# A change to a kernel

A Trainium2 kernel in Tile. Each change is traced through the code before it is run; then its result is given, and at the end why.

## The inputs

From the reference program:

~~~python
D_MODEL = 1024
BATCH = 1
SEQ = 2048
DEPTH = 1
DEC_BATCH = 1
DEC_SEQ = 1024
PAST_LEN = 128
CONV_WIDTH = 512
CONV_KERNEL = 31
N_HEADS = 4
HEAD_DIM = 64
V_DIM = 2 * HEAD_DIM
ATTN_WIDTH = N_HEADS * V_DIM
QK_WIDTH = N_HEADS * 2 * HEAD_DIM
ROPE_THETA = 10000.0
Q_BLOCK = 128
ALPHA = (2.0 * DEPTH) ** 0.25
BETA = (8.0 * DEPTH) ** -0.25
LN_EPS = 1e-5
SPLIT_SIZES = (CONV_WIDTH, CONV_WIDTH, CONV_WIDTH,
               QK_WIDTH, QK_WIDTH, ATTN_WIDTH,
               ATTN_WIDTH,
               D_MODEL, D_MODEL)
IN_WIDTH = sum(SPLIT_SIZES)
SPLIT_POINTS = tuple(int(v) for v in np.cumsum(SPLIT_SIZES)[:-1])
kernel_name = "hybrid_conformer_diffattn_encoder"
_first_inputs = setup_inputs
_narrow_inputs = setup_inputs
~~~

The reference program's inputs, by name, type and shape:

~~~text
x_prompt: float32 [1, 2048, 1024]
x_sample: float32 [1, 1024, 1024]
w_in: float32 [1, 1024, 5632]
b_in: float32 [1, 5632]
conv_dw: float32 [1, 31, 512]
conv_dw_b: float32 [1, 512]
conv_ln_g: float32 [1, 512]
conv_ln_b: float32 [1, 512]
w_conv_proj: float32 [1, 512, 1024]
b_conv_proj: float32 [1, 1024]
lam_q1: float32 [1, 64]
lam_k1: float32 [1, 64]
lam_q2: float32 [1, 64]
lam_k2: float32 [1, 64]
subln_g: float32 [1, 128]
w_attn_o: float32 [1, 512, 1024]
w_out: float32 [1, 1024, 1024]
b_out: float32 [1, 1024]
ln_g: float32 [1, 1024]
ln_b: float32 [1, 1024]
~~~

## The kernel

This version passes the check below.

~~~python
import math
from collections import defaultdict
from contextlib import ExitStack
import numpy as np
import concourse.bass as bass
import concourse.tile as tile
from concourse import mybir
from concourse._compat import with_exitstack
F32 = mybir.dt.float32
F32R = mybir.dt.float32r
AF = mybir.ActivationFunctionType
ALU = mybir.AluOpType
PSUM = bass.MemoryType.PSUM
DRAM = bass.MemoryType.DRAM
P = 128
DM = 1024
KT = DM // P
CW = 512
CT = CW // P
TAPS = 31
HALO = (TAPS - 1) // 2
NH = 4
HD = 64
TB = 1024
LENS = (2048, 1024)
LAM_INIT = 0.8 - 0.6 * math.exp(-0.3 * 0)
ALPHA = 2.0 ** 0.25
EPS = 1e-5
SCALE = 1.0 / math.sqrt(HD)
KAPPA = 2.0 ** -11
LAGS = (6, 4)
NE = 8
NST = NH * sum(LENS) // P
ROOT_MAX = 1.8446742e19
GLU_A, GLU_B, CGATE, Q, K, V, AGATE, MCONV, MATTN = 0, 2, 4, 6, 8, 10, 12, 14, 18
@with_exitstack
def encoder_kernel(ctx: ExitStack, tc: tile.TileContext, t: dict):
    nc = tc.nc
    const = ctx.enter_context(tc.tile_pool(name="const", bufs=1))
    dram = ctx.enter_context(tc.tile_pool(name="dram", bufs=1, space=DRAM))
    def cload(name, shape, src=None):
        s = const.tile(shape, F32, name=name)
        nc.sync.dma_start(s, t[name] if src is None else src)
        return s
    bin_sb = cload("b_in_cols", [P, 44])
    dw_sb = cload("conv_dw", [P, CT, TAPS])
    cvec = cload("conv_vecs", [P, 3, CT])
    bcp = cload("b_conv_proj", [P, KT])
    subg = cload("subln_g", [P, 1])
    ident = cload("ident", [P, P])
    lamv = cload("lam", [P, 4, HD], bass.AP(
        tensor=t["lam"].tensor, offset=t["lam"].offset, ap=[[0, P], [HD, 4], [1, HD]]))
    ones_c = const.tile([P, P], F32, name="ones_c")
    nc.vector.memset(ones_c, 1.0 / CW)
    ones1 = const.tile([P, P], F32, name="ones1")
    nc.vector.memset(ones1, 1.0)
    ones_r = const.tile([P, P], F32R, name="ones_r")
    nc.vector.tensor_copy(ones_r, ones1)
    eps_t = const.tile([P, 1], F32, name="eps_t")
    nc.vector.memset(eps_t, EPS)
    zeros = const.tile([P, HALO], F32, name="zeros")
    nc.vector.memset(zeros, 0.0)
    lprod = const.tile([P, 2, HD], F32, name="lprod")
    nc.vector.tensor_mul(lprod, lamv[:, 0:4:2, :], lamv[:, 1:4:2, :])
    lsum = const.tile([P, 2], F32, name="lsum")
    nc.vector.reduce_sum(lsum, lprod, axis=mybir.AxisListType.X)
    nc.vector.tensor_scalar_min(lsum, lsum, 85.0)
    lexp = const.tile([P, 2], F32, name="lexp")
    nc.scalar.activation(lexp, lsum, AF.Exp)
    neglam = const.tile([P, 1], F32, name="neglam")
    nc.vector.tensor_sub(neglam, lexp[:, 1:2], lexp[:, 0:1])
    nc.vector.tensor_scalar_add(neglam, neglam, -LAM_INIT)
    nc.vector.tensor_scalar(neglam, neglam, 1e30, -1e30, op0=ALU.min, op1=ALU.max)
    lscale = const.tile([P, 1], F32, name="lscale")
    nc.vector.tensor_scalar(lscale, neglam, -1.0, 1.0, op0=ALU.mult, op1=ALU.max)
    nc.vector.tensor_max(lscale, lscale, neglam)
    nc.vector.reciprocal(lscale, lscale)
    kscale = const.tile([P, 1], F32, name="kscale")
    nc.vector.tensor_scalar_mul(kscale, lscale, KAPPA)
    thr = const.tile([P, 1], F32, name="thr")
    nc.vector.tensor_scalar_mul(thr, lscale, ROOT_MAX)
    nc.vector.tensor_mul(thr, thr, thr)
    epsl = const.tile([P, 1], F32, name="epsl")
    nc.vector.tensor_scalar_mul(epsl, lscale, math.sqrt(EPS))
    nc.vector.tensor_mul(epsl, epsl, epsl)
    nc.vector.tensor_scalar_max(epsl, epsl, 1e-35)
    gsub = const.tile([P, 1], F32, name="gsub")
    nc.vector.tensor_scalar_mul(gsub, subg, 1.0 - LAM_INIT)
    qd, kd, vd, sd, ud, cgd, agd, mcd, mad, ogd = ([] for _ in range(10))
    for g, L in enumerate(LENS):
        qd.append([dram.tile([2, P, L], F32, name=f"qd{g}_{h}") for h in range(NH)])
        kd.append([dram.tile([2, P, L], F32, name=f"kd{g}_{h}") for h in range(NH)])
        vd.append(dram.tile([2, L // P, P, CW], F32, name=f"vd{g}"))
        sd.append([dram.tile([P, L], F32, name=f"sd{g}_{i}") for i in range(CT)])
        ud.append([dram.tile([P, L + 2 * HALO], F32, name=f"ud{g}_{i}") for i in range(CT)])
        cgd.append([dram.tile([P, L], F32, name=f"cgd{g}_{i}") for i in range(CT)])
        agd.append([dram.tile([P, L], F32, name=f"agd{g}_{i}") for i in range(CT)])
        mcd.append([dram.tile([P, L], F32, name=f"mcd{g}_{i}") for i in range(KT)])
        mad.append([dram.tile([P, L], F32, name=f"mad{g}_{i}") for i in range(KT)])
        ogd.append([dram.tile([P, L], F32, name=f"ogd{g}_{i}") for i in range(NH)])
    def split(pool, tag, src, shape, bufs, lo_engine=None):
        hi = pool.tile(shape, F32R, name=tag + "h", bufs=bufs)
        lo = pool.tile(shape, F32R, name=tag + "l", bufs=bufs)
        nc.scalar.activation(hi, src, AF.Copy)
        (lo_engine or nc.vector).tensor_sub(lo, src, hi.bitcast(F32))
        return hi, lo
    def mm3(ps, a, b, first, last):
        (ah, al), (bh, bl) = a, b
        nc.tensor.matmul(ps, ah, bh, start=first, stop=False)
        nc.tensor.matmul(ps, al, bh, start=False, stop=False)
        nc.tensor.matmul(ps, ah, bl, start=False, stop=last)
    with ExitStack() as st:
        pool = lambda **k: st.enter_context(tc.tile_pool(reuse_waits="tile", **k))
        xp = pool(name="a_x", bufs=9)
        wp = pool(name="a_w", bufs=2)
        ev = pool(name="a_ev", bufs=2)
        psA = pool(name="a_ps", bufs=7, space=PSUM)
        psB = pool(name="a_ps2", bufs=1, space=PSUM)
        bv = ev.tile([P, CW], F32, name="bv", bufs=1)
        nc.sync.dma_start(bv, bass.AP(tensor=t["b_v"].tensor, offset=t["b_v"].offset, ap=[[0, P], [1, CW]]))
        def load_raw(src):
            raw = ev.tile([P, TB], F32, name="raw", bufs=4)
            nc.sync.dma_start(raw, src)
            return raw
        def load_w(c):
            hi = wp.tile([P, KT, 256], F32R, name="wh")
            lo = wp.tile([P, KT, 256], F32R, name="wl")
            for i in range(2):
                raw = load_raw(t["w_in"][c, :, 4 * i:4 * i + 4])
                ph, pl = hi[:, 4 * i:4 * i + 4], lo[:, 4 * i:4 * i + 4]
                raw = raw.rearrange("p (k f) -> p k f", f=256)
                nc.scalar.activation(ph, raw, AF.Copy)
                nc.gpsimd.tensor_sub(pl, raw, ph.bitcast(F32))
            return hi, lo
        def conv_chunk(g, n):
            t0 = n * 512
            acc = ev.tile([P, CT, 512], F32, name="acc", bufs=1)
            us = []
            for c in range(CT):
                u = ev.tile([P, 512 + 2 * HALO], F32, name="uc", bufs=3)
                nc.sync.dma_start(u, ud[g][c][:, t0:t0 + 512 + 2 * HALO])
                for k in range(TAPS):
                    src = u[:, k:k + 512]
                    if k == 0:
                        nc.vector.tensor_scalar(acc[:, c], src, dw_sb[:, c, 0:1], cvec[:, 0, c:c + 1],
                                                op0=ALU.mult, op1=ALU.add)
                    else:
                        nc.vector.scalar_tensor_tensor(acc[:, c], src, dw_sb[:, c, k:k + 1], acc[:, c],
                                                       op0=ALU.mult, op1=ALU.add)
                    yield
            sm = ev.tile([P, 512], F32, name="cvtmp", bufs=4)
            nc.gpsimd.tensor_add(sm, acc[:, 0], acc[:, 1])
            sm2 = ev.tile([P, 512], F32, name="cvtmp", bufs=4)
            nc.gpsimd.tensor_add(sm2, acc[:, 2], acc[:, 3])
            nc.gpsimd.tensor_add(sm, sm, sm2)
            yield
            mean = psB.tile([P, 512], F32, name="psB")
            nc.tensor.matmul(mean, ones_c, sm, start=True, stop=True)
            for c in range(CT):
                nc.vector.tensor_sub(acc[:, c], acc[:, c], mean)
                yield
            for c in range(CT):
                s = ev.tile([P, 512], F32, name="cvsq", bufs=2)
                nc.scalar.activation(s, acc[:, c], AF.Square)
                if c == 0:
                    q2 = s
                else:
                    nc.gpsimd.tensor_add(s, q2, s)
                    q2 = s
            yield
            var = psB.tile([P, 512], F32, name="psB")
            nc.tensor.matmul(var, ones_c, q2, start=True, stop=True)
            sd_ = ev.tile([P, 512], F32, name="cvtmp", bufs=4)
            nc.scalar.activation(sd_, var, AF.Sqrt, bias=eps_t)
            rs = ev.tile([P, 512], F32, name="cvtmp", bufs=4)
            nc.vector.reciprocal(rs, sd_)
            for _ in range(5):
                yield
            for c in range(CT):
                nc.vector.tensor_mul(acc[:, c], acc[:, c], rs)
                sg = ev.tile([P, 512], F32, name="cvsq", bufs=2)
                nc.scalar.activation(sg, acc[:, c], AF.Sigmoid, bias=cvec[:, 2, c:c + 1], scale=cvec[:, 1, c:c + 1])
                nc.vector.tensor_scalar(acc[:, c], acc[:, c], cvec[:, 1, c:c + 1], cvec[:, 2, c:c + 1],
                                        op0=ALU.mult, op1=ALU.add)
                nc.gpsimd.tensor_mul(acc[:, c], acc[:, c], sg)
                nc.sync.dma_start(sd[g][c][:, t0:t0 + 512], acc[:, c])
                yield
        convs = []
        def pump(n):
            while n and convs:
                if next(convs[0], "end") == "end":
                    convs.pop(0)
                else:
                    n -= 1
        order = []
        for i in range(2):
            order += [GLU_B + i, GLU_A + i]
        order += [K, K + 1, Q, Q + 1, V, V + 1, CGATE, CGATE + 1, AGATE, AGATE + 1]
        order += list(range(MCONV, MCONV + 4)) + list(range(MATTN, MATTN + 4))
        def etile(name="ev", shape=(P, 512), bufs=9, dt=F32):
            return ev.tile(list(shape), dt, name=name, bufs=bufs)
        def esplit(src):
            hi, lo = etile(dt=F32R), etile(dt=F32R)
            nc.scalar.activation(hi, src, AF.Copy)
            nc.vector.tensor_sub(lo, src, hi.bitcast(F32))
            return hi.bitcast(F32), lo.bitcast(F32)
        class Block:
            pass
        def evac(B, c, j, n, ps):
            g, f = B.g, 2 * c + j
            bias = bin_sb[:, f:f + 1]
            r0 = n * 512
            t0 = B.b * TB + r0
            if c in (GLU_B, GLU_B + 1):
                s = etile("glub", bufs=4)
                nc.scalar.activation(s, ps, AF.Sigmoid, bias=bias)
                B.glub[j, n] = s
            elif c in (GLU_A, GLU_A + 1):
                s = B.glub[j, n]
                nc.vector.scalar_tensor_tensor(s, ps, bias, s, op0=ALU.add, op1=ALU.mult)
                nc.sync.dma_start(ud[g][2 * (c - GLU_A) + j][:, HALO + t0:HALO + t0 + 512], s)
            elif c in (CGATE, CGATE + 1, AGATE, AGATE + 1):
                s, s2 = etile(), etile()
                nc.scalar.activation(s, ps, AF.Sigmoid, bias=bias)
                nc.vector.scalar_tensor_tensor(s2, ps, bias, s, op0=ALU.add, op1=ALU.mult)
                dst = cgd if c < AGATE else agd
                i = 2 * (c - (CGATE if c < AGATE else AGATE)) + j
                nc.sync.dma_start(dst[g][i][:, t0:t0 + 512], s2)
            elif c >= MCONV:
                s = etile()
                nc.scalar.activation(s, ps, AF.Sigmoid, bias=bias)
                dst, i = (mcd, 2 * (c - MCONV) + j) if c < MATTN else (mad, 2 * (c - MATTN) + j)
                nc.sync.dma_start(dst[g][i][:, t0:t0 + 512], s)
            else:
                h = 2 * (c - (Q if c < K else K)) + j
                q, sw, qc = etile(), etile(), etile()
                nc.scalar.activation(q, ps, AF.Identity, bias=bias)
                nc.vector.scalar_tensor_tensor(qc, ps, bias, B.cos[:, r0:r0 + 512], op0=ALU.add, op1=ALU.mult)
                for a in range(4):
                    d = a ^ 1
                    nc.sync.dma_start(sw[d * 32:(d + 1) * 32], q[a * 32:(a + 1) * 32])
                nc.gpsimd.tensor_mul(sw, sw, B.sin[:, r0:r0 + 512])
                nc.gpsimd.tensor_add(qc, qc, sw)
                qh, ql = esplit(qc)
                dst = qd if c < K else kd
                nc.sync.dma_start(dst[g][h][0, :, t0:t0 + 512], qh)
                nc.sync.dma_start(dst[g][h][1, :, t0:t0 + 512], ql)
        def evac_v(B, c, tt, ps):
            o = (c - V) * 256
            vt, vh, vl = (etile("v", (P, 256), 6, d) for d in (F32, F32R, F32R))
            nc.vector.tensor_add(vt, ps, bv[:, o:o + 256])
            nc.scalar.activation(vh, vt, AF.Copy)
            nc.vector.tensor_sub(vl, vt, vh.bitcast(F32))
            nc.sync.dma_start(vd[B.g][0, B.b * 8 + tt, :, o:o + 256], vh.bitcast(F32))
            nc.sync.dma_start(vd[B.g][1, B.b * 8 + tt, :, o:o + 256], vl.bitcast(F32))
        def load_x(bi, k, raw):
            hi = xp.tile([P, TB], F32R, name="xh")
            lo = xp.tile([P, TB], F32R, name="xl")
            nc.scalar.activation(hi, raw, AF.Copy)
            nc.vector.tensor_sub(lo, raw, hi.bitcast(F32))
            return hi, lo
        def start_block(bi):
            B = Block()
            B.bi, (B.g, B.b) = bi, blocks[bi]
            B.xs, B.glub = [], {}
            L = LENS[B.g]
            p0 = B.b * TB
            B.cos, B.sin = etile("cos", (P, TB), 1), etile("sin", (P, TB), 1)
            nc.sync.dma_start(B.cos, t["cos"][:, p0:p0 + TB])
            nc.sync.dma_start(B.sin, t["sin"][:, p0:p0 + TB])
            if B.b == 0:
                for c in range(CT):
                    nc.sync.dma_start(ud[B.g][c][:, 0:HALO], zeros)
                    nc.sync.dma_start(ud[B.g][c][:, HALO + L:], zeros)
            return B
        blocks = [(0, 0), (0, 1), (1, 0)]
        seq = [(bi, c) for bi in range(len(blocks)) for c in order]
        B = start_block(0)
        ws = [load_w(seq[0][1])]
        for k in range(KT):
            B.xs.append(load_x(0, k, load_raw(t["xT"][0, :, k, :])))
        for si, (bi, c) in enumerate(seq):
            w = ws.pop(0)
            last, first = c == order[-1], c == order[0]
            if si + 1 < len(seq):
                ws.append(load_w(seq[si + 1][1]))
            rate = 3 if bi == 0 else 5
            mm = lambda ps, j, n, k: mm3(ps, [wx[:, k, j * P:(j + 1) * P] for wx in w],
                                         [xx[:, n * 512:(n + 1) * 512] for xx in B.xs[k]], k == 0, k == KT - 1)
            jn = [(j, n) for j in range(2) for n in range(2)]
            if c in (V, V + 1):
                for tt in range(TB // P):
                    ps = psA.tile([P, 512], F32, name="psA")
                    for k in range(KT):
                        mm3(ps[:, :256], [xx[:, tt * P:(tt + 1) * P] for xx in B.xs[k]],
                            [wx[:, k] for wx in w], k == 0, k == KT - 1)
                    evac_v(B, c, tt, ps[:, :256])
                    pump(rate // 2)
            elif last or first:
                nxt = []
                raws = [load_raw(t["xT"][bi + 1, :, k, :]) for k in range(2)] if last and bi + 1 < len(blocks) else []
                pss = {x: psA.tile([P, 512], F32, name="psA") for x in jn}
                for k in range(KT):
                    for j, n in jn:
                        mm(pss[j, n], j, n, k)
                    if raws:
                        nxt.append(load_x(bi + 1, k, raws[k]))
                        if k + 2 < KT:
                            raws.append(load_raw(t["xT"][bi + 1, :, k + 2, :]))
                for j, n in jn:
                    evac(B, c, j, n, pss[j, n])
                pump(4 * rate)
                if nxt:
                    B = start_block(bi + 1)
                    B.xs = nxt
            else:
                for j, n in jn:
                    ps = psA.tile([P, 512], F32, name="psA")
                    for k in range(KT):
                        mm(ps, j, n, k)
                    evac(B, c, j, n, ps)
                    pump(rate)
            if c == GLU_A + 1:
                todo = [0, 1] if B.g else ([0] if B.b == 0 else [1, 2, 3])
                convs += [conv_chunk(B.g, n) for n in todo]
        pump(10 ** 6)
    stats = const.tile([P, 2, NST], F32, name="stats")
    col0 = [h * LENS[0] // P for h in range(NH)], [NH * LENS[0] // P + h * LENS[1] // P for h in range(NH)]
    with ExitStack() as st:
        pool = lambda **k: st.enter_context(tc.tile_pool(reuse_waits="tile", **k))
        kvp = pool(name="b_kv", bufs=2)
        ep = pool(name="b_e", bufs=NE)
        ap_ = pool(name="b_at", bufs=3)
        sm = pool(name="b_sm", bufs=4)
        psS = pool(name="b_s", bufs=2, space=PSUM)
        psT = pool(name="b_t", bufs=2, space=PSUM)
        psO = pool(name="b_o", bufs=2, space=PSUM)
        def load_kv(g, h):
            L = LENS[g]
            km, vv = [], []
            for c in range(2):
                kk = kvp.tile([P, 2048], F32R, name="km", bufs=4)
                for i in range(2):
                    nc.sync.dma_start(kk.bitcast(F32)[i * HD:(i + 1) * HD, :L], kd[g][h][i, c * HD:(c + 1) * HD, :])
                km.append(kk)
            for i in range(2):
                vx = kvp.tile([P, 16, P], F32R, name="vv", bufs=4)
                nc.sync.dma_start(vx.bitcast(F32)[:, :L // P, :],
                                  vd[g][i, :, :, h * P:(h + 1) * P].rearrange("t p e -> p t e"))
                vv.append(vx)
            return km, vv
        class Pair:
            def __init__(self, g, h, qp):
                self.g, self.h, self.qp, self.L = g, h, qp, LENS[g]
                self.steps, self.lag = self.L // 256, LAGS[g]
                self.at, self.e, self.mx = 10 ** 6, {}, {}
                self.col = col0[g][h] + 2 * qp
            def load(self, kv):
                self.km, self.vv = kv
                self.qt = []
                for c in range(2):
                    for i in range(2):
                        qq = kvp.tile([P, 256], F32R, name=f"qq{c}{i}", bufs=2)
                        for r in range(2):
                            nc.sync.dma_start(qq.bitcast(F32)[r * HD:(r + 1) * HD, :],
                                              qd[self.g][self.h][i, c * HD:(c + 1) * HD, self.qp * 256:self.qp * 256 + 256])
                        self.qt.append(qq)
        def score(p, j, c, hf):
            if hf == 0:
                p.e[j, c] = ep.tile([P, 2048], F32, name="e")
                p.mx[j, c] = sm.tile([P, 2], F32, name="mx")
            mx = p.mx[j, c]
            s = psS.tile([P, 1024], F32, name="s")
            for n in range(2):
                k0 = hf * 1024 + n * 512
                for i in range(2):
                    nc.tensor.matmul(s[:, n * 512:(n + 1) * 512], p.qt[2 * c + i][:, j * P:(j + 1) * P],
                                     p.km[c][:, k0:k0 + 512], start=i == 0, stop=i == 1)
            nc.vector.tensor_scalar(p.e[j, c][:, hf * 1024:(hf + 1) * 1024], s, -SCALE,
                                    mx[:, hf - 1:hf] if hf else None, op0=ALU.mult, op1=ALU.min,
                                    accum_out=mx[:, hf:hf + 1])
        def soften(p, j, c):
            nh = p.L // 1024
            e = p.e[j, c][:, :p.L]
            if c == 0:
                sc = stats[:, 1, p.col + j:p.col + j + 1]
            else:
                sc = sm.tile([P, 1], F32, name="ssum")
            nc.scalar.activation(e, e, AF.Exp, bias=p.mx[j, c][:, nh - 1:nh], scale=-1.0, accum_out=sc)
            return sc
        def combine(p, j, sc):
            e, e0 = p.e[j, 1][:, :p.L], p.e[j, 0][:, :p.L]
            cc = sm.tile([P, 1], F32, name="cc")
            nc.vector.reciprocal(cc, sc)
            nc.gpsimd.tensor_mul(cc, cc, stats[:, 1, p.col + j:p.col + j + 1])
            nc.gpsimd.tensor_scalar(e, e, cc, neglam, op0=ALU.mult, op1=ALU.mult)
            nc.gpsimd.tensor_add(e0, e0, e)
        def turn(p, kg):
            tp = psT.tile([P, 2, 256], F32, name="tp")
            for i in range(2):
                for j in range(2):
                    kt = kg * 2 + i
                    nc.tensor.transpose(tp[:, i, j * P:(j + 1) * P], p.e[j, 0][:, kt * P:(kt + 1) * P], ident)
            ah = ap_.tile([P, 2, 256], F32R, name="ah")
            nc.scalar.activation(ah, tp, AF.Copy)
            return tp, ah
        def rest(tp, ah):
            al = ap_.tile([P, 2, 256], F32R, name="al")
            nc.vector.tensor_sub(al, tp, ah.bitcast(F32))
            return al
        def product(p, kg, ah, al):
            if kg == 0:
                p.ops = psO.tile([P, 512], F32, name="ops")
            for i in range(2):
                kt = kg * 2 + i
                mm3(p.ops[:, :256], (p.vv[0][:, kt], p.vv[1][:, kt]), (ah[:, i], al[:, i]), kt == 0, kt == p.L // P - 1)
        def squares(p):
            ot = sm.tile([P, 256], F32, name="ot", bufs=2)
            nc.scalar.activation(ot, p.ops[:, :256], AF.Copy)
            nc.sync.dma_start(ogd[p.g][p.h][:, p.qp * 256:p.qp * 256 + 256], ot)
            sq = sm.tile([P, 256], F32, name="sq", bufs=2)
            nc.scalar.activation(sq, ot, AF.Square, scale=kscale)
            return sq
        def sums(p, sq):
            for j in range(2):
                nc.tensor.matmul(p.ops[:, 256 + j:257 + j], sq[:, j * P:(j + 1) * P], ones1[:, 0:1], start=True, stop=True)
            nc.vector.tensor_copy(stats[:, 0, p.col:p.col + 2], p.ops[:, 256:258])
        pairs = [Pair(g, h, qp) for g in range(2) for h in range(NH) for qp in range(LENS[g] // 256)]
        todo, ready = [], []
        for p in pairs:
            todo += [(p, j, c, hf) for j in range(2) for c in range(2) for hf in range(p.L // 1024)]
            ready += [(p, i) for i in range(p.steps)]
        eng = mybir.EngineType
        with tc.manual_schedule(engines={eng.PE, eng.DVE, eng.Activation, eng.Pool}):
            now, kv, before, live = 0, {}, None, [0]
            pairs[0].load(load_kv(0, 0))
            for x in pairs[:1]:
                kv[x.g, x.h] = (x.km, x.vv)
            early, mid, late = defaultdict(list), defaultdict(list), defaultdict(list)
            while todo or ready or before or max(late, default=0) > now:
                now += 1
                for f in early.pop(now, ()):
                    f()
                if todo and (todo[0][3] or live[0] < NE):
                    p, j, c, hf = todo.pop(0)
                    live[0] += hf == 0
                    if (j, c, hf) == (0, 0, 0):
                        nxt = pairs.index(p) + 1
                        if nxt < len(pairs):
                            x = pairs[nxt]
                            if (x.g, x.h) not in kv:
                                kv[x.g, x.h] = load_kv(x.g, x.h)
                            x.load(kv[x.g, x.h])
                    score(p, j, c, hf)
                    if (j, c, hf) == (1, 1, p.L // 1024 - 1):
                        p.at = now + p.lag
                    if hf == p.L // 1024 - 1:
                        def f(p=p, j=j, c=c, now=now):
                            sc = soften(p, j, c)
                            if c == 1:
                                def f():
                                    combine(p, j, sc)
                                    live[0] -= 1
                                early[now + 2].append(f)
                        mid[now + 1].append(f)
                for again in range(2):
                    cur = None
                    if ready and ready[0][0].at + ready[0][1] <= now:
                        w, kg = ready.pop(0)
                        cur = w, kg, *turn(w, kg)
                        live[0] -= kg == w.steps - 1 and 2
                    if not again:
                        for f in mid.pop(now, ()):
                            f()
                    if before:
                        product(*before)
                        w, kg = before[:2]
                        if kg == w.steps - 1:
                            sq = squares(w)
                            late[now + 1].append(lambda w=w, sq=sq: sums(w, sq))
                    before = cur and (cur[0], cur[1], cur[3], rest(*cur[2:]))
                    if not (ready and ready[0][0].at + ready[0][1] < now):
                        break
                for f in late.pop(now, ()):
                    f()
    s0, s1 = stats[:, 0], stats[:, 1]
    nc.vector.reciprocal(s1, s1)
    for _ in range(2):
        nc.vector.scalar_tensor_tensor(s0, s1, 1.0 / KAPPA, s0, op0=ALU.mult, op1=ALU.mult)
    rr = const.tile([P, NST], F32, name="rr")
    nc.vector.tensor_scalar(rr, s0, 1.0 / P, epsl, op0=ALU.mult, op1=ALU.add)
    nc.vector.reciprocal(rr, rr)
    nc.vector.tensor_scalar(s0, s0, thr, lscale, op0=ALU.is_le, op1=ALU.mult)
    nc.vector.tensor_mul(s1, s1, s0)
    nc.scalar.activation(rr, rr, AF.Sqrt)
    nc.vector.tensor_mul(rr, rr, s1)
    rrh = const.tile([P, NST], F32R, name="rrh")
    nc.vector.tensor_copy(rrh, rr)
    nc.vector.tensor_sub(rr, rr, rrh.bitcast(F32))
    with ExitStack() as st:
        wr = st.enter_context(tc.tile_pool(name="c_w", bufs=1))
        io = st.enter_context(tc.tile_pool(name="c_io", bufs=2))
        mp = st.enter_context(tc.tile_pool(name="c_m", bufs=1))
        psY = st.enter_context(tc.tile_pool(name="c_y", bufs=4, space=PSUM))
        psZ = st.enter_context(tc.tile_pool(name="c_z", bufs=4, space=PSUM))
        def load_res(name, nk):
            hi = wr.tile([P, nk, DM], F32R, name=name + "_h")
            lo = wr.tile([P, nk, DM], F32R, name=name + "_l")
            for k in range(nk):
                raw = io.tile([P, DM], F32, name="xr", bufs=5)
                nc.sync.dma_start(raw, t[name][:, k, :])
                nc.scalar.activation(hi[:, k], raw, AF.Copy)
                nc.gpsimd.tensor_sub(lo[:, k], raw, hi[:, k].bitcast(F32))
            return hi, lo
        def bload(name):
            s = wr.tile([P, DM], F32, name=name + "_b")
            nc.sync.dma_start(s, bass.AP(tensor=t[name].tensor, offset=t[name].offset, ap=[[0, P], [1, DM]]))
            return s
        wc = load_res("w_conv_proj", CT)
        wo = load_res("w_attn_o", NH)
        bo, lg, lb = bload("b_out"), bload("ln_g"), bload("ln_b")
        for g, L in enumerate(LENS):
            for b in range(L // 512):
                t0 = b * 512
                uh, og = [], []
                for i in range(CT):
                    for d1, d2, dst, tg in ((sd, cgd, uh, "u"), (ogd, agd, og, "o")):
                        x1 = io.tile([P, 512], F32, name="x1")
                        nc.sync.dma_start(x1, d1[g][i][:, t0:t0 + 512])
                        x2 = io.tile([P, 512], F32, name="x2")
                        nc.sync.dma_start(x2, d2[g][i][:, t0:t0 + 512])
                        if tg == "u":
                            nc.vector.tensor_mul(x1, x1, x2)
                        else:
                            rb = psZ.tile([P, 512], F32, name="z")
                            for n, r in enumerate((rrh.bitcast(F32), rr)):
                                dg = io.tile([P, 4, P], F32R, name="dg")
                                for j in range(4):
                                    qi = col0[g][i] + 4 * b + j
                                    nc.gpsimd.tensor_scalar(dg[:, j], ident, r[:, qi:qi + 1], 0.0, op0=ALU.mult, op1=ALU.add)
                                nc.tensor.matmul(rb, ones_r, dg.rearrange("p a b -> p (a b)"), start=n == 0, stop=n == 1)
                            nc.vector.scalar_tensor_tensor(x1, x1, gsub, x2, op0=ALU.mult, op1=ALU.mult)
                            nc.vector.tensor_mul(x1, x1, rb)
                        dst.append(split(mp, tg, x1, [P, 512], 4))
                mg = []
                for f in range(KT):
                    yc = psY.tile([P, 512], F32, name="y")
                    for k in range(CT):
                        mm3(yc, (wc[0][:, k, f * P:(f + 1) * P], wc[1][:, k, f * P:(f + 1) * P]), uh[k],
                            k == 0, k == CT - 1)
                    ya = psY.tile([P, 512], F32, name="y")
                    for k in range(NH):
                        mm3(ya, (wo[0][:, k, f * P:(f + 1) * P], wo[1][:, k, f * P:(f + 1) * P]), og[k],
                            k == 0, k == NH - 1)
                    mc = io.tile([P, 512], F32, name="mc")
                    nc.sync.dma_start(mc, mcd[g][f][:, t0:t0 + 512])
                    ma = io.tile([P, 512], F32, name="ma")
                    nc.sync.dma_start(ma, mad[g][f][:, t0:t0 + 512])
                    nc.vector.scalar_tensor_tensor(mc, yc, bcp[:, f:f + 1], mc, op0=ALU.add, op1=ALU.mult)
                    nc.vector.tensor_mul(ma, ya, ma)
                    nc.gpsimd.tensor_add(mc, mc, ma)
                    mg.append(split(mp, "m", mc, [P, 512], KT + 1))
                xrs, bsts = [], []
                for tt in range(4):
                    r0 = (0 if g == 0 else LENS[0]) + t0 + tt * P
                    xr = io.tile([P, DM], F32, name="xr", bufs=5)
                    nc.sync.dma_start(xr, t["x"][r0:r0 + P, :])
                    nc.vector.scalar_tensor_tensor(xr, xr, ALPHA, bo, op0=ALU.mult, op1=ALU.add)
                    xrs.append(xr)
                    bsts.append(io.tile([P, 2, 6], F32, name="bst", bufs=5))
                for n in range(2):
                    zs = [psZ.tile([P, 512], F32, name="z") for _ in range(4)]
                    for k in range(KT):
                        raw = io.tile([P, 512], F32, name="zraw")
                        nc.sync.dma_start(raw, t["w_out"][:, k, n * 512:(n + 1) * 512])
                        wzt = split(io, "z", raw, [P, 512], 3, nc.gpsimd)
                        mh, ml = mg[k]
                        for tt in range(4):
                            mm3(zs[tt], (mh[:, tt * P:(tt + 1) * P], ml[:, tt * P:(tt + 1) * P]), wzt, k == 0, k == KT - 1)
                    for tt in range(4):
                        xr = xrs[tt]
                        nc.vector.tensor_add(xr[:, n * 512:(n + 1) * 512], xr[:, n * 512:(n + 1) * 512], zs[tt])
                        nc.vector.bn_stats(bsts[tt][:, n], xr[:, n * 512:(n + 1) * 512])
                for tt in range(4):
                    xr, bst = xrs[tt], bsts[tt]
                    mv = io.tile([P, 4], F32, name="mv")
                    nc.vector.bn_aggr(mv[:, 0:2], bst)
                    nc.scalar.activation(mv[:, 2:3], mv[:, 1:2], AF.Sqrt, bias=eps_t)
                    nc.vector.reciprocal(mv[:, 2:3], mv[:, 2:3])
                    nc.vector.scalar_tensor_tensor(mv[:, 3:4], mv[:, 0:1], -1.0, mv[:, 2:3], op0=ALU.mult, op1=ALU.mult)
                    nc.scalar.activation(xr, xr, AF.Identity, bias=mv[:, 3:4], scale=mv[:, 2:3])
                    nc.vector.tensor_mul(xr, xr, lg)
                    nc.vector.tensor_add(xr, xr, lb)
                    nc.sync.dma_start(t["y"][g][t0 + tt * P:t0 + (tt + 1) * P, :], xr)
def _rope_tables():
    pos = np.arange(2048, dtype=np.float32)
    inv = (np.float32(1.0) / np.power(np.float32(10000.0), np.arange(0, HD, 2, dtype=np.float32) / np.float32(HD)))
    ang = (pos[None, :] * inv.astype(np.float32)[:, None]).astype(np.float32)
    c, s = np.cos(ang), np.sin(ang)
    cos = np.concatenate([c, c, c, c], axis=0)
    sin = np.concatenate([-s, s, -s, s], axis=0)
    return np.ascontiguousarray(cos, np.float32), np.ascontiguousarray(sin, np.float32)
def kernel(x_prompt, x_sample, w_in, b_in, conv_dw, conv_dw_b, conv_ln_g, conv_ln_b, w_conv_proj, b_conv_proj,
           lam_q1, lam_k1, lam_q2, lam_k2, subln_g, w_attn_o, w_out, b_out, ln_g, ln_b):
    import concourse.bacc as _bacc
    from concourse.bass_utils import run_bass_kernel_spmd as _run
    f = lambda a: np.ascontiguousarray(np.asarray(a))
    x = np.concatenate([f(x_prompt)[0], f(x_sample)[0]], axis=0)
    cos, sin = _rope_tables()
    cols = lambda v: v.reshape(-1, P).T
    host = {
        "xT": x.reshape(3, TB, KT, P).transpose(0, 3, 2, 1),
        "x": x,
        "w_in": f(w_in)[0].reshape(KT, P, 22, 256).transpose(2, 1, 0, 3),
        "b_in_cols": cols(f(b_in)[0]),
        "b_v": f(b_in)[0][2560:3072].reshape(1, CW),
        "conv_dw": f(conv_dw)[0].T.reshape(CT, P, TAPS).transpose(1, 0, 2),
        "conv_vecs": np.stack([cols(f(v)[0]) for v in (conv_dw_b, conv_ln_g, conv_ln_b)], axis=1),
        "w_conv_proj": f(w_conv_proj)[0].reshape(CT, P, DM).transpose(1, 0, 2),
        "b_conv_proj": cols(f(b_conv_proj)[0]),
        "lam": np.concatenate([f(lam_q1), f(lam_k1), f(lam_q2), f(lam_k2)], axis=0).reshape(1, 4, HD),
        "subln_g": f(subln_g)[0].reshape(P, 1),
        "w_attn_o": f(w_attn_o)[0].reshape(NH, P, DM).transpose(1, 0, 2),
        "w_out": f(w_out)[0].reshape(KT, P, DM).transpose(1, 0, 2),
        "b_out": f(b_out), "ln_g": f(ln_g), "ln_b": f(ln_b),
        "cos": cos, "sin": sin, "ident": np.eye(P, dtype=np.float32),
    }
    nc = _bacc.Bacc("TRN2", target_bir_lowering=False, num_devices=1)
    arrays, t = {}, {}
    for name, a in host.items():
        a = np.ascontiguousarray(a)
        arrays["in_" + name] = a
        t[name] = nc.dram_tensor("in_" + name, a.shape, mybir.dt.from_np(a.dtype), kind="ExternalInput").ap()
    t["y"] = [nc.dram_tensor(f"out_{g}", (L, DM), F32, kind="ExternalOutput").ap() for g, L in enumerate(LENS)]
    with tile.TileContext(nc) as tc:
        encoder_kernel(tc, t)
    r = _run(nc, [arrays], core_ids=[0])
    return tuple(r.results[0][f"out_{g}"].reshape(1, L, DM) for g, L in enumerate(LENS))
~~~

## The check

Each version is built for the chip and then run in the instruction-level simulator with its race detector on. The run must end, and the outputs must be finite and agree with the reference within bounds. A version can fail by a data race, a semaphore race, a deadlock, NaN or inf, wrong values, a read of memory that it has not written, or a refusal by the build. The simulator fills memory that was never written with NaN and refuses most reads of bytes that still belong to an earlier tile. Tile gives a tile its slot at its first write; tiles of one tag take their slots in the order in which the code first writes them, while other ready work may be reordered; a deadlock over slots is found when the kernel is built. The race detector takes semaphore waits and drains, with what follows from them, as order. Queue order serves between TensorE's matmuls and transposes, except in the row-tile case below; on another engine it does not order a compute instruction's write after an earlier compute instruction's read, whatever the distance. It also counts as data races, when nothing orders them, two engines on one PSUM bank and 32-partition quadrant, reads included; two matmuls from different row tiles of one tiling mode into one bank and quadrant; and two Pool instructions in which different Q7 cores both read or both write the same 16 partitions, the cores being counted from each operand's start partition. A wait on an engine's compute instruction covers its earlier compute instructions. Most reads of SBUF or PSUM bytes last written under another tensor's name are refused, padding included.

## Change 1, to the kernel above

~~~diff
--- before.py
+++ after.py
@@ -28,7 +28,7 @@
 EPS = 1e-5
 SCALE = 1.0 / math.sqrt(HD)
 KAPPA = 2.0 ** -11
-LAGS = (6, 4)
+LAGS = (7, 5)
 NE = 8
 NST = NH * sum(LENS) // P
 ROOT_MAX = 1.8446742e19
@@ -367,7 +367,9 @@
                         self.qt.append(qq)
         def score(p, j, c, hf):
             if hf == 0:
-                p.e[j, c] = ep.tile([P, 2048], F32, name="e")
+                if c == 0 or p.L == 2048:
+                    p.tile = ep.tile([P, 2048], F32, name="e")
+                p.e[j, c] = p.tile[:, c * p.L % 2048:][:, :p.L]
                 p.mx[j, c] = sm.tile([P, 2], F32, name="mx")
             mx = p.mx[j, c]
             s = psS.tile([P, 1024], F32, name="s")
@@ -381,7 +383,7 @@
                                     accum_out=mx[:, hf:hf + 1])
         def soften(p, j, c):
             nh = p.L // 1024
-            e = p.e[j, c][:, :p.L]
+            e = p.e[j, c]
             if c == 0:
                 sc = stats[:, 1, p.col + j:p.col + j + 1]
             else:
@@ -389,7 +391,7 @@
             nc.scalar.activation(e, e, AF.Exp, bias=p.mx[j, c][:, nh - 1:nh], scale=-1.0, accum_out=sc)
             return sc
         def combine(p, j, sc):
-            e, e0 = p.e[j, 1][:, :p.L], p.e[j, 0][:, :p.L]
+            e, e0 = p.e[j, 1], p.e[j, 0]
             cc = sm.tile([P, 1], F32, name="cc")
             nc.vector.reciprocal(cc, sc)
             nc.gpsimd.tensor_mul(cc, cc, stats[:, 1, p.col + j:p.col + j + 1])
@@ -443,7 +445,7 @@
                     f()
                 if todo and (todo[0][3] or live[0] < NE):
                     p, j, c, hf = todo.pop(0)
-                    live[0] += hf == 0
+                    live[0] += hf == 0 and (c == 0 or p.L == 2048)
                     if (j, c, hf) == (0, 0, 0):
                         nxt = pairs.index(p) + 1
                         if nxt < len(pairs):
@@ -460,8 +462,8 @@
                             if c == 1:
                                 def f():
                                     combine(p, j, sc)
-                                    live[0] -= 1
-                                early[now + 2].append(f)
+                                    live[0] -= p.L == 2048
+                                late[now + 2].append(f)
                         mid[now + 1].append(f)
                 for again in range(2):
                     cur = None
@@ -476,8 +478,10 @@
                         product(*before)
                         w, kg = before[:2]
                         if kg == w.steps - 1:
-                            sq = squares(w)
-                            late[now + 1].append(lambda w=w, sq=sq: sums(w, sq))
+                            def f(w=w, now=now):
+                                sq = squares(w)
+                                late[now + 2].append(lambda: sums(w, sq))
+                            mid[now + 1].append(f)
                     before = cur and (cur[0], cur[1], cur[3], rest(*cur[2:]))
                     if not (ready and ready[0][0].at + ready[0][1] < now):
                         break
@@ -532,7 +536,7 @@
                         if tg == "u":
                             nc.vector.tensor_mul(x1, x1, x2)
                         else:
-                            rb = psZ.tile([P, 512], F32, name="z")
+                            rb = psY.tile([P, 512], F32, name="y")
                             for n, r in enumerate((rrh.bitcast(F32), rr)):
                                 dg = io.tile([P, 4, P], F32R, name="dg")
                                 for j in range(4):
~~~

### Trace

1. The diff, hunk by hunk.
 - `LAGS` goes from (6, 4) to (7, 5); it feeds `p.at`.
 - `score`: for L = 1024, one `"e"` tile (2048 fp32) holds c = 0 and c = 1 as two halves. `p.e[j, c]` becomes a slice.
 - `soften` and `combine` use these slices directly.
 - `live[0]` is raised once per tile: every c for L = 2048, only c = 0 for L = 1024.
 - `combine` moves from `early[now + 2]` to `late[now + 2]` and releases one tile only for L = 2048.
 - `squares` moves from directly after the last product to `mid[now + 1]`; `sums` moves to `late[now + 2]`.
 - Phase C: `rb` moves from tag `"z"` in `psZ` to tag `"y"` in `psY`.

2. Slices. `c * p.L % 2048` is `(c * p.L) % 2048`. L = 2048 gives 0 for both c, then `[:, :2048]`. L = 1024 gives 0 and 1024, then 1024 columns each, ending at 2048. `todo` runs (0,0),(0,1),(1,0),(1,1) in (j, c), so `p.tile` at c = 1 is the tile made one entry earlier with the same j. The L = 1024 write uses hf = 0, columns 0 to 1024 of the slice. Every byte that `soften`, `combine` and `turn` read has been written.

3. Tile count. L = 2048: four raises per pair, two lowered by `combine`, two by the last turn. L = 1024: two raises, two lowered by the last turn, which emits the last reads of both c = 0 halves; both `combine` calls come earlier. The sum is zero per pair.

4. Is `combine` still ahead of its readers? With the last score of a pair at T, `soften` runs in `mid[T+1]` and `combine` in `late[T+2]`. The first turn is at T+7 or T+5 at the earliest. The order holds. `ssum` has 4 buffers and lives about one trip; `mx` has 4 and lives until `soften`. Neither runs out.

5. Can `psO` (2 banks) deadlock with `sums` one trip later? The tight place is the change of g, where turns catch up two per trip. Let T = 0 be the last score of the last L = 2048 pair, P0. Its turns are at 7 to 14. P1 scores in trips 1 to 4 and is due at 9; P2 scores 5 to 8, due 13; P3 scores 9 to 12, due 17.
 Live count: 5 after trip 0, 6 at trip 1, 5 after `combine` at 2, 6 at 3, 7 at 5, 5 after the previous pair's last turn at 6, 6 at 7, 7 at 9, 8 at 11. P4 is held at 13 and 14 and starts at 15.
 Products: P0's last in the second pass of 14, `sums` in `late[16]`. P1's first at 15 and last at 16, `sums` in `late[18]`. P2's first at 17, after P0's `sums`. P2's last at 18, `sums` in `late[20]`. P3's first at 19, after P1's `sums` at 18. P3 k2 is due at 19, which is not less than 19, so the catch-up ends. Two `ops` tiles at most are open, so no cycle.

6. PSUM bank of `ops`. `sums` issues `start=True` into columns 256 and 257 of the bank that holds the product. As the Trainium skill's PSUM page has it, such a matmul clears written-bits of the bank and not the data; the product group is finished and `squares` has been issued as a reader in an earlier trip. The Tile dependency on the bank covers ScalarE against TensorE.

7. Does every deferred function get called? The old last product put an entry into `late[now + 1]`, and the loop runs on `while todo or ready or before or max(late, default=0) > now`. The new line is `mid[now + 1].append(f)`. The condition does not look at `mid`. For a middle pair, `todo`, `ready` or `before` keeps the loop going, so `mid.pop(now, ())` meets it in the next trip.

8. The last pair is g = 1, h = 3, qp = 3. Let its last score be at S, so `at` = S + 5.
 - Turns k = 0..3 are at S+5 to S+8 when not overdue. In trip S+8 `before` becomes k = 3 and `ready` is empty.
 - Trip S+9: `todo` and `ready` are empty, `before` is set, so the loop enters. `cur` is None. `mid.pop(S+9)` runs before the product and finds nothing for this pair. `product(*before)` runs, kg = 3 equals `steps - 1`, and `mid[S+10].append(f)` is made. Then `before = cur and (...)` is None.
 - `late` at that point: the final `combine` was at `late[S+2]`, already popped. The preceding pair's last product was four trips earlier, at S+5, so its `sums` was in `late[S+7]`, popped. `late` is empty, and `0 > S+9` is false. The loop ends.
 So `squares` and `sums` of the last pair are never emitted.

9. Could some backlog rescue it? A `late` key above the final product's trip X requires the preceding pair's last product at X−1 or later. Four products separate them at no more than two per trip, so that trip is at most X−2 and its key at most X, which is not greater than X. The loss occurs on every schedule, since the Python loop is fixed at build time.

10. What goes missing. `squares` is the only writer of `ogd[1][3][:, 768:1024]`. `sums` is the only writer of `stats[:, 0, p.col:p.col + 2]`; `col0[1][3]` is 64 + 24 = 88, plus 6 gives columns 94 and 95 of 96. No memset covers `stats`. `stats[:, 1]` columns are written by `soften`.

11. Who reads them. `nc.vector.reciprocal(s1, s1)` is complete. Then `scalar_tensor_tensor(s0, s1, 1.0 / KAPPA, s0, ...)` reads all 96 columns of `stats[:, 0]`, of which 94 and 95 were never written. Later `d1[g][i][:, t0:t0 + 512]` with g = 1, i = 3, t0 = 512 reads the unwritten part of `ogd[1][3]`. Either read is of memory that the kernel has not written.

12. Phase C `rb`. `psY` and `psZ` have 4 one-bank buffers each, 8 in all, unchanged. `rb` is read by `tensor_mul(x1, x1, rb)` before any `yc` or `ya` of that block is written, and depends on none of them. The operand remains a [P, 512] fp32 PSUM tile; the VectorE op has one PSUM input. Closed.

13. Weighing. The slices, live count, `psO` rotation and `rb` move hold. The certain fault is the exit condition that ignores `mid`: the last pair's `squares` and `sums` are dropped. The first thing met should be the VectorE read of `stats[:, 0]` columns 94 and 95, never written. The forecast is a failure by a read of unwritten memory.

Verdict before the run: it reads memory that it has not written, or goes out of bounds (chance of passing: 3 in 100).

### Result

The version read memory that it had not written, or went out of bounds.

~~~text
RuntimeError: Attempt to read data for sbuf tensor stats_11188 (id: 1072) accessed memory that's partially uninitialized
~~~

## Trying a fix

Steps 7 to 11 found it. `stats` in the message is the tile whose columns 94 and 95 of `stats[:, 0]` stay unwritten, because `mid[now + 1].append(f)` is not seen by the `while` condition. "partially uninitialized" fits 94 written columns of 96. The condition has to count pending `mid` entries too.

~~~diff
--- before.py
+++ after.py
@@ -440,5 +440,5 @@
                 kv[x.g, x.h] = (x.km, x.vv)
             early, mid, late = defaultdict(list), defaultdict(list), defaultdict(list)
-            while todo or ready or before or max(late, default=0) > now:
+            while todo or ready or before or max(*mid, *late, 0, 0) > now:
                 now += 1
                 for f in early.pop(now, ()):
~~~

After the last product in trip S+9, the key S+10 in `mid` keeps the loop going. `squares` is issued there and puts `sums` at `late[S+11]`, which admits one more trip. Columns 94 and 95 and the tail of `ogd[1][3]` are then written. No tile is added beyond those of every earlier pair, and `psO` is free at the end. The remaining risk is a fault in phase B or C that the read hid; the traced counts make that unlikely. Chance of passing: 90 in 100.

The patched version passed the check.

The run confirms that counting `mid` in the `while` condition ends the failure; the patched version was not run on a chip. The patch cures the fault: the last pair's `squares` and `sums` are now emitted. It takes back nothing of the change and adds no wait between earlier instructions, only the trips that the deferred work needs. `early` is outside the condition too, but nothing is appended to it any more, so it needs no mending.

## Why change 1 failed

The deciding rule is the loop's own condition, in the code: what is deferred is emitted only if the loop still makes the trip under whose key it stands. The ban on reading unwritten bytes is the check's. In the earlier kernel `squares` ran at once and `late[now + 1]` kept the loop alive.

A chip would be harmed too, by the code: `ogd[1][3][:, 768:1024]` and two statistics columns would hold leftovers that phase C uses (not run).

The trace in hindsight. The forecast was right. Step 8 decided it by running the last pair to S+9, and step 9 rightly excluded a rescue by backlog.

Step 5 is false in part. The gate `todo[0][3] or live[0] < NE` also holds a c = 1 entry of an L = 1024 pair, since its `hf` is 0, although that entry takes no new tile. The live count reaches 8 at trip 11, so P3's last score is held at 12, 13 and 14 and comes at 15; P3 is due at 20, not 17, and P4 starts at 16, not 15. P2's last product is then at 19 with `sums` in `late[21]`, and P3's first product is at 21, after P1's `sums` at 18. At most two `ops` tiles are still open, so the step's conclusion stands, and steps 8 and 9 do not rest on those trips.

The result settles that the `stats` read stops the run. The pass of the patched version shows that the slices, the tile count, the `psO` rotation and `rb` under tag `"y"`, all unchanged there, pass the check together; no run tested one of them alone. No step rested on left-out lines.

To carry over. When deferred work in a build-time software pipeline moves to another queue, check that the loop's exit condition covers that queue, or that other pending work keeps the loop going until the queue's last entry is called. Run the last item by hand until its final write is emitted.
